# Two mixing layers, then recurrent, state-space, attention and MLP branches

A Trainium2 kernel in Tile, and a series of changes to it. Each change is traced through the code, then its result is given.

The kernel runs `first_half`, two layers that mix Fourier, pooling and four-head latent attention, and then `second_half`, whose four branches, gated embedding and MLP end in eight output tiles. Most float32 matmul operands are split into a high and a low float32r tile, and `mm3` adds three products per term in a PSUM bank. Most SBUF tiles come from tags of fixed size (`s` 29, `t` 11, `w` 6, `l` 2) and matmul outputs from single PSUM banks of tag `b`. In `attend`, the score steps of one head are interleaved with the `output` steps of earlier query groups and with `keys` for the next head and `values` for heads 2 and 3. Tile derives every semaphore from the tile accesses and gives a slot at a tile's first write, in code order within a tag.

## The inputs

The reference program's inputs, by name, type and shape:

~~~text
x: float32 [1, 1024, 1024]
meta_tokens: float32 [16, 1024]
norm_w: float32 [2, 1024]
w_in: float32 [2, 1024, 2240]
fourier_w: float32 [2, 4, 64, 64]
pool_w: float32 [2, 4, 64, 64]
pool_scale: float32 [2, 256]
q_norm_w: float32 [2, 384]
w_uq: float32 [2, 384, 768]
kv_norm_w: float32 [2, 256]
w_ukv: float32 [2, 256, 1024]
w_out: float32 [2, 1024, 1024]
final_norm_w: float32 [1024]
p_2: float32 [1, 1, 1024, 256]
w_in_2: float32 [1, 1024, 6916]
s5_lambda_re_2: float32 [1, 16, 64]
s5_lambda_im_2: float32 [1, 16, 64]
s5_log_dt_2: float32 [1, 16]
s5_b_re_2: float32 [1, 16, 64, 16]
s5_b_im_2: float32 [1, 16, 64, 16]
s5_c_re_2: float32 [1, 16, 16, 64]
s5_c_im_2: float32 [1, 16, 16, 64]
s5_d_2: float32 [1, 16, 16]
s5_glu_w_2: float32 [1, 256, 256]
s5_glu_b_2: float32 [1, 256]
fox_f_bias_2: float32 [1, 4]
rwkv_mu_2: float32 [1, 1024]
rwkv_w0_2: float32 [1, 256]
rwkv_w2_2: float32 [1, 64, 256]
rwkv_a0_2: float32 [1, 256]
rwkv_a2_2: float32 [1, 64, 256]
rwkv_g2_2: float32 [1, 128, 256]
rwkv_k_k_2: float32 [1, 256]
rwkv_k_a_2: float32 [1, 256]
rwkv_r_k_2: float32 [1, 4, 64]
rwkv_lnx_g_2: float32 [1, 256]
rwkv_lnx_b_2: float32 [1, 256]
w_branch_2: float32 [1, 4, 256, 1024]
w_out_2: float32 [1, 1024, 1024]
ln1_g_2: float32 [1, 1024]
ln1_b_2: float32 [1, 1024]
mlp_w1_2: float32 [1, 1024, 4096]
mlp_w2_2: float32 [1, 4096, 1024]
ple_w_2: float32 [1, 256, 1024]
ple_gate_w_2: float32 [1, 1024, 1024]
ln2_g_2: float32 [1, 1024]
ln2_b_2: float32 [1, 1024]
~~~

## The kernel

This version passes the check below. Parts that the changes do not touch are left out, as marked.

~~~python
import math
from contextlib import ExitStack, contextmanager
import numpy as np
import concourse.bacc as bacc
import concourse.bass as bass
import concourse.tile as tile
from concourse import bass_utils, mybir
from concourse.masks import make_identity
from concourse._compat import with_exitstack
F32 = mybir.dt.float32
F32R = mybir.dt.float32r
AF = mybir.ActivationFunctionType
ALU = mybir.AluOpType
AX = mybir.AxisListType
PSUM = bass.MemoryType.PSUM
DRAM = bass.MemoryType.DRAM
P = 128
NM = 16
L1 = 1040
LP = 1044
CH = 348
W = 1048
NCHUNK = [(0, 348), (348, 348), (696, 348)]
TCHUNK = [(0, 512), (512, 512)]
KT = 116
TURN = (6.28125, 0.001934051513671875, 1.2556659146094242e-06)
PI_BELOW = 3.1415925
ALPHA = 2.0**0.25
SPILLED = (0, 2)
MLP_CHUNKS = (6, 6, 5, 5, 5, 5)
NSLOT = 29
NTEMP = 11
NWEIGHT = 6
NLOAD = 2
class Core:
    def __init__(self, ctx, tc):
        self.tc = tc
        self.nc = tc.nc
        self.pool = ctx.enter_context(tc.tile_pool(name="slots", bufs=NSLOT))
        self.cp = ctx.enter_context(tc.tile_pool(name="consts", bufs=1))
        self.psum = ctx.enter_context(tc.tile_pool(name="banks", bufs=8, space=PSUM))
        self.dr = ctx.enter_context(tc.tile_pool(name="spill", bufs=1, space=DRAM))
        self.n = 0
        self.filler, self.debt = None, 0.0
        nc = self.nc
        self.ident = self.cp.tile([P, P], F32, name="ident")
        make_identity(nc, self.ident)
        self.ones = self.cp.tile([P, P], F32, name="ones")
        nc.vector.memset(self.ones, 1.0)
        self.eps = {}
        for v in (1e-6, 1e-5, 64e-5, 0.0):
            self.eps[v] = self.cp.tile([P, 1], F32, name=self.nm("eps"))
            nc.vector.memset(self.eps[v], v)
    @contextmanager
    def phase(self, name):
        old = self.cp
        with self.tc.tile_pool(name=name, bufs=1) as self.cp:
            yield
        self.cp = old
    def nm(self, s):
        self.n += 1
        return f"{s}_{self.n}"
    def slot(self, s, dt=F32):
        return self.pool.tile([P, W], dt, tag="s", name=self.nm(s), bufs=NSLOT)
    def temp(self, s, dt=F32):
        return self.pool.tile([P, W], dt, tag="t", name=self.nm(s), bufs=NTEMP)
    def side(self, s, dt=F32):
        return self.pool.tile([P, W], dt, tag="l", name=self.nm(s), bufs=NLOAD)
    def bank(self, s):
        return self.psum.tile([P, 512], F32, tag="b", name=self.nm(s), bufs=8)
    def load(self, s, ap):
        t = self.side(s)
        self.nc.sync.dma_start(out=t[:, : ap.shape[-1]], in_=ap)
        return t
    def feed(self, us):
        self.debt += us
        while self.filler is not None and self.debt > 0:
            t = next(self.filler, None)
            if t is None:
# ... lines 80 to 84 left out
    def split(self, hi, lo, src):
        nc = self.nc
        nc.scalar.copy(hi, src)
        nc.vector.tensor_tensor(lo, src, hi.bitcast(F32), ALU.subtract)
    def split_new(self, s, src, n, new=None):
        new = new or self.slot
        hi = new(s + "h", F32R)
        lo = new(s + "l", F32R)
        self.split(hi[:, :n], lo[:, :n], src[:, :n])
        return hi, lo
    def weight(self, s, ap):
        part, k, m = ap.shape
        n = k * m
        new = lambda x, dt: self.pool.tile([P, 1040], dt, tag="w", name=self.nm(x), bufs=NWEIGHT)
        raw, hi, lo = new(s, F32), new(s + "h", F32R), new(s + "l", F32R)
        self.nc.sync.dma_start(out=raw[:part, :n].rearrange("p (k m) -> p k m", k=k), in_=ap)
        self.split(hi[:part, :n], lo[:part, :n], raw[:part, :n])
        return (
            hi[:part, :n].rearrange("p (k m) -> p k m", k=k),
            lo[:part, :n].rearrange("p (k m) -> p k m", k=k),
        )
    def mm3(self, out, a, b, start, stop):
        mm = self.nc.tensor.matmul
        mm(out, a[0], b[0], start=start, stop=False)
        mm(out, a[0], b[1], start=False, stop=False)
        mm(out, a[1], b[0], start=False, stop=stop)
    def proj(self, w, x, chunks, evac, off=0):
        wh, wl = w
        for c, (lo, n) in enumerate(chunks):
            o = self.bank("pj")[: wh.shape[2], :n]
            t = slice(off + lo, off + lo + n)
            for k, (xh, xl) in enumerate(x):
                self.mm3(o, (wh[:, k, :], wl[:, k, :]), (xh[:, t], xl[:, t]), k == 0, k == len(x) - 1)
            evac(c, lo, n, o)
    def proj_side_by_side(self, ws, x, chunks, evacs, off=0, before=None):
        outs = [[self.bank("pj")[: w[0].shape[2], :n] for _, n in chunks] for w in ws]
        for k in range(len(x)):
            xh, xl = x[k]
            for (wh, wl), out in zip(ws, outs):
                for o, (lo, n) in zip(out, chunks):
                    t = slice(off + lo, off + lo + n)
                    self.mm3(o, (wh[:, k, :], wl[:, k, :]), (xh[:, t], xl[:, t]), k == 0, k == len(x) - 1)
        if before is not None:
            before()
        for out, evac in zip(outs, evacs):
            for c, (lo, n) in enumerate(chunks):
                evac(c, lo, n, out[c])
    def squares(self, tiles, n, off=0):
        nc = self.nc
        acc = None
        for t in tiles:
            sq = self.temp("sq")
            nc.scalar.activation(sq[:, :n], t[:, off : off + n], AF.Square)
            if acc is None:
                acc = sq
            else:
                nc.vector.tensor_tensor(acc[:, :n], acc[:, :n], sq[:, :n], ALU.add)
        return acc
    def inv_root(self, dst, acc, n, d, eps, floor=None, heads=None):
        nc = self.nc
        e = 1 if heads is None else 2
        m = P if n % P == 0 else KT
        nt = n // m
        r = self.cp.tile([P, 2 * 9], F32, tag="ir", name=self.nm("ir"), bufs=2)
        ps = self.bank("ms")
        for j in range(nt):
            rhs = self.ones[:, 0:1] if heads is None else heads
            nc.tensor.matmul(ps[:m, j * e : (j + 1) * e], acc[:, j * m : (j + 1) * m], rhs, start=True, stop=True)
        nc.scalar.activation(r[:m, : nt * e], ps[:m, : nt * e], AF.Sqrt, bias=self.eps[eps][:m], scale=1.0 / d)
        if floor is not None:
            nc.vector.tensor_scalar(r[:m, : nt * e], r[:m, : nt * e], floor, None, ALU.max)
        nc.vector.reciprocal(r[:m, : nt * e], r[:m, : nt * e])
        per = 512 // m
        for j0 in range(0, nt, per):
            ps = self.bank("mb")
            k = min(per, nt - j0)
            for j in range(j0, j0 + k):
                o = ps[:, (j - j0) * m : (j - j0 + 1) * m]
                col = r[:m, j * e : (j + 1) * e]
                lhs = col.to_broadcast([m, P]) if e == 1 else col.unsqueeze(2).to_broadcast([m, 2, 64])
                nc.tensor.matmul(o, lhs, self.ident[:m, :m], start=True, stop=True)
            nc.scalar.copy(dst[:, j0 * m : j0 * m + k * m], ps[:, : k * m])
class Fourier:
    def __init__(self, c, a, l):
# ... lines 169 to 173 left out
        self.cw = c.cp.tile([P, 512], F32, name=c.nm("fcw"), tag="fcw")
# ... lines 175 to 186 left out
    def fold(self, x):
# ... lines 188 to 195 left out
        f = [fo[:, i * 261 : (i + 1) * 261] for i in range(4)]
        for i, (src, op) in enumerate(((p_, ALU.add), (m_, ALU.subtract), (p_, ALU.subtract), (m_, ALU.add))):
            nc.vector.tensor_tensor(f[i][:, 0:260], src[:, 0:260], src[:, 520:260:-1], op)
            if i in (0, 3):
                nc.vector.tensor_copy(f[i][:, 260:261], src[:, 260:261])
            else:
                nc.vector.memset(f[i][:, 260:261], 0.0)
        self.folds.append(f)
    def finish(self, gate):
        c, nc, a = self.c, self.c.nc, self.a
        y = [c.temp("fy") for t in range(2)]
        for par in range(2):
            z01 = (c.temp("fzh", F32R), c.temp("fzl", F32R))
            z2 = c.temp("fz2", F32R)
            z = [(z01[0][:, :512], z01[1][:, :512]), (z01[0][:, 512:1024], z01[1][:, 512:1024]), (z2[:, :512], z2[:, 512:1024])]
            tabs = []
            for n in range(3):
                tb = c.temp("ftb", F32R)
                nc.gpsimd.dma_start(out=tb[:87, :1048], in_=a["fourier_tab"][par, n])
                tabs.append(tb)
            for n in range(3):
                ps = c.bank("fz")
                for s in range(2):
                    for t in range(2):
                        nc.tensor.matmul(
                            ps[:87, s * 256 + t * P : s * 256 + (t + 1) * P],
                            self.folds[t][par * 2 + s][:, n * 87 : (n + 1) * 87],
                            self.cw[:, (t * 2 + s) * P : (t * 2 + s + 1) * P],
                            start=True,
                            stop=True,
                        )
                c.split(z[n][0][:87], z[n][1][:87], ps[:87])
            for t in range(2):
                pab = [c.bank("fab"), c.bank("fab")]
                for s in range(2):
                    zs = slice(s * 256 + t * P, s * 256 + (t + 1) * P)
                    th, tl = slice(s * 262, (s + 1) * 262), slice(524 + s * 262, 524 + (s + 1) * 262)
                    for n in range(3):
                        c.mm3(
                            pab[s][:, :262],
                            (z[n][0][:87, zs], z[n][1][:87, zs]),
                            (tabs[n][:87, th], tabs[n][:87, tl]),
# ... lines 238 to 240 left out
                b = c.cp.tile([P, 262], F32, name=c.nm("fb"), tag="fb", bufs=1)
                nc.scalar.copy(b, pab[1][:, :262])
                pa = pab[0]
                yt = y[t]
                if par == 0:
# ... lines 246 to 250 left out
        for t in range(2):
            nc.gpsimd.tensor_tensor(gate[t][:, :L1], gate[t][:, :L1], y[t][:, :L1], ALU.mult)
            nc.vector.memset(gate[t][:, L1:LP], 0.0)
def pool_prep(c, t, x, pconst):
    nc = c.nc
    xp, s, s2 = c.temp("pxp"), c.temp("ps"), c.temp("ps2")
    if t == 0:
        pad = 4
        nc.vector.memset(xp[:, 0:pad], 0.0)
        nc.vector.memset(xp[:, pad + L1 : W], 0.0)
        nc.scalar.copy(xp[:, pad : pad + L1], x[:, :L1])
        nc.vector.memset(s[:, 0:1], 0.0)
        nc.vector.tensor_tensor(s[:, 1:W], xp[:, 0 : W - 1], xp[:, 1:W], ALU.add)
        nc.vector.tensor_copy(s2[0:64, pad : pad + L1], s[0:64, pad : pad + L1])
        nc.vector.tensor_tensor(
            s2[64:128, pad : pad + L1], s[64:128, pad - 1 : pad - 1 + L1], s[64:128, pad + 1 : pad + 1 + L1], ALU.add
        )
        off = pad
    else:
        nc.vector.tensor_tensor(s2[:, 1:L1], x[:, 0 : L1 - 1], x[:, 1:L1], ALU.add)
        nc.vector.tensor_copy(s2[:, 0:1], x[:, 0:1])
        nc.vector.tensor_copy(s2[:, L1 : L1 + 1], x[:, L1 - 1 : L1])
# ... lines 273 to 283 left out
    y = c.slot("py")
    nc.vector.memset(y[:, L1:LP], 0.0)
    nc.vector.scalar_tensor_tensor(
        y[:, 8 : L1 - 8],
        s2[:, off + 8 : off + L1 - 8],
        pconst[:, t * 17 + 16 : t * 17 + 17],
        x[:, 8 : L1 - 8],
        ALU.mult,
        ALU.subtract,
    )
    for q, (u, v) in enumerate(((0, 8), (L1 - 8, L1))):
        k = t * 17 + q * 8
        nc.vector.tensor_tensor(y[:, u:v], s2[:, off + u : off + v], pconst[:, k : k + 8], ALU.mult)
        nc.vector.tensor_tensor(y[:, u:v], y[:, u:v], x[:, u:v], ALU.subtract)
    return y
def pool_finish(c, a, l, ys, gate, pscale):
    nc = c.nc
    w = c.weight("pw", a["pool_w"][l])
    for t in range(2):
        x = c.split_new("py", ys[t], LP, c.temp)
        g = gate[t]
        def evac(i, lo, n, ps, g=g, t=t):
            nc.vector.scalar_tensor_tensor(
                g[:, lo : lo + n], ps, pscale[:, t : t + 1], g[:, lo : lo + n], ALU.mult, ALU.mult
            )
        c.proj((w[0][:, t : t + 1, :], w[1][:, t : t + 1, :]), [x], NCHUNK, evac)
def rope(c, dst, src, n, tab):
    nc = c.nc
    sh = c.temp("rsh")
    nc.vector.stream_shuffle(sh[:, :n], src[:, :n], [(i + 16) % 32 for i in range(32)])
    nc.gpsimd.tensor_tensor(sh[:, :n], sh[:, :n], tab[1][:, :n], ALU.mult)
    nc.vector.tensor_tensor(dst[:, :n], src[:, :n], tab[0][:, :n], ALU.mult)
    nc.vector.tensor_tensor(dst[:, :n], dst[:, :n], sh[:, :n], ALU.add)
class Mla:
    SCALE = (128 + 64) ** -0.5
    def __init__(self, c, a, l, last):
        self.c, self.a, self.l = c, a, l
        if last:
            q, g = [(NM + i * P, P) for i in range(8)], 2
        else:
            q, g = [(i * KT, KT) for i in range(9)], 3
        self.groups = [q[i : i + g] for i in range(0, len(q), g)]
    def normed(self, ts, w, d):
        c, nc = self.c, self.c.nc
        r = c.temp("r")
        c.inv_root(r, c.squares(ts, LP), LP, d, 1e-6)
        for i, t in enumerate(ts):
            nc.vector.scalar_tensor_tensor(t[:, :LP], t[:, :LP], w[:, i : i + 1], r[:, :LP], ALU.mult, ALU.mult)
        return ts
    def prepare_keys(self, ckv, kr, kvw):
        c = self.c
        self.kvn = [c.split_new("kn", t, LP) for t in self.normed(ckv, kvw, 256)]
        tab = (c.load("cos", self.a["rope_cos"]), c.load("sin", self.a["rope_sin"]))
        kro = c.temp("kro")
        rope(c, kro, kr, LP, tab)
        self.kr = c.split_new("kr", kro, LP)
    def prepare_queries(self, cq, qw):
        c = self.c
        self.qn = [c.split_new("qn", t, LP, c.temp) for t in self.normed(cq, qw, 384)]
        self.tab = (c.load("cos", self.a["rope_cos"]), c.load("sin", self.a["rope_sin"]))
    def queries(self):
        c, nc, a, l = self.c, self.c.nc, self.a, self.l
        scale = self.SCALE
        self.qrope, self.q = {}, {}
        def rotary(pr):
            wq = c.weight("wqr", a["w_q"][l, 4 + pr])
            qr = c.temp("qr")
            def evac_qr(i, lo, n, ps):
                nc.scalar.activation(qr[:, lo : lo + n], ps, AF.Copy, scale=scale)
            c.proj(wq, self.qn, NCHUNK, evac_qr)
            qro = c.temp("qro")
            rope(c, qro, qr, LP, self.tab)
            for e in range(2):
                q2 = c.slot("q2", F32R)
                me, ot = (slice(0, 64), slice(64, 128)) if e == 0 else (slice(64, 128), slice(0, 64))
                nc.scalar.copy(q2[me, :LP], qro[me, :LP])
                nc.vector.tensor_tensor(q2[ot, :LP], qro[me, :LP], q2[me, :LP].bitcast(F32), ALU.subtract)
                self.qrope[2 * pr + e] = (q2, me)
        def plain(h):
            wq = c.weight("wq", a["w_q"][l, h])
            qh, ql = c.slot("qh", F32R), c.slot("ql", F32R)
            def evac_q(i, lo, n, ps):
                nc.scalar.activation(qh[:, lo : lo + n], ps, AF.Copy, scale=scale)
                nc.vector.scalar_tensor_tensor(
                    ql[:, lo : lo + n], ps, scale, qh[:, lo : lo + n].bitcast(F32), ALU.mult, ALU.subtract
                )
            c.proj(wq, self.qn, NCHUNK, evac_q)
            self.q[h] = (qh, ql)
        for pr in range(2):
            rotary(pr)
            plain(2 * pr)
            plain(2 * pr + 1)
        self.qn = None
    def values(self, pr, vt):
        c, l = self.c, self.l
        wv = c.weight("wv", self.a["w_v"][l, pr])
        s = [c.slot("v", F32R) for _ in range(5)]
        for kt in range(9):
            ps = c.bank("v")
            ts = slice(kt * KT, (kt + 1) * KT)
            for k in range(2):
                kh, kl = self.kvn[k]
                c.mm3(ps[:KT, :256], (kh[:, ts], kl[:, ts]), (wv[0][:, k, :], wv[1][:, k, :]), k == 0, k == 1)
            if kt < 8:
                o = (kt % 4) * 256
                hi, lo = s[kt // 4][:KT, o : o + 256], s[2 + kt // 4][:KT, o : o + 256]
            else:
                hi, lo = s[4][:KT, 0:256], s[4][:KT, 256:512]
            c.split(hi, lo, ps[:KT, :256])
            vt.append((hi, lo))
            yield
    def keys(self, h, out):
        c = self.c
        wk = c.weight("wk", self.a["w_k"][self.l, h])
        new = c.slot if h % 2 == 0 else c.side
        kh, kl = new("kh", F32R), new("kl", F32R)
        out[h] = (kh, kl)
        for lo, n in NCHUNK:
            t = slice(lo, lo + n)
            ps = c.bank("k")
            for k in range(2):
                xh, xl = self.kvn[k]
                c.mm3(ps[:, :n], (wk[0][:, k, :], wk[1][:, k, :]), (xh[:, t], xl[:, t]), k == 0, k == 1)
            c.split(kh[:, t], kl[:, t], ps[:, :n])
            yield
    def scores(self, h, k, q0, n, tiles):
        c, nc = self.c, self.c.nc
        (qh, ql), (kh, kl), (krh, krl), (q2, me) = self.q[h], k, self.kr, self.qrope[h]
        qs = slice(q0, q0 + n)
        mx = c.cp.tile([P, 8], F32, name=c.nm("mx"), tag="mx", bufs=12)
        parts = []
        for x, (lo, m) in enumerate(NCHUNK):
            m = min(m, L1 - lo)
            ks = slice(lo, lo + m)
            o = c.bank("sc")[:n, :m]
            c.mm3(o, (qh[:, qs], ql[:, qs]), (kh[:, ks], kl[:, ks]), True, False)
            nc.tensor.matmul(o, q2[:, qs], krh[:, ks], start=False, stop=False)
            nc.tensor.matmul(o, q2[me, qs], krl[me, ks], start=False, stop=True)
            nc.vector.tensor_reduce(mx[:n, x : x + 1], o, AX.X, ALU.max)
            parts.append((ks, o))
            if x == 2:
                nc.vector.tensor_reduce(mx[:n, 3:4], mx[:n, 0:3], AX.X, ALU.max, negate=True)
                p = c.temp("p")
                nc.vector.memset(p[:n, L1:LP], 0.0)
                for x, (ks, o) in enumerate(parts):
                    nc.scalar.activation(p[:n, ks], o, AF.Exp, bias=mx[:n, 3:4], accum_out=mx[:n, 4 + x : 5 + x])
                nc.vector.tensor_reduce(mx[:n, 7:8], mx[:n, 4:7], AX.X, ALU.add)
                nc.vector.reciprocal(mx[:n, 7:8], mx[:n, 7:8])
                tiles.append((p, mx))
            yield
    def output(self, h, vt, grp, tiles, gate):
        c, nc = self.c, self.c.nc
        gn = sum(n for _, n in grp)
        g0 = grp[0][0]
        kb = 512 // gn
        per = W // gn // kb * kb
        pts = {}
        ps = c.bank("rb")
        x = 0
        for (_, n), (p, mx) in zip(grp, tiles):
            nc.tensor.matmul(ps[:, x : x + n], mx[:n, 7:8].to_broadcast([n, P]), c.ident[:n, :n], start=True, stop=True)
            x += n
        nc.vector.tensor_tensor(gate[:, g0 : g0 + gn], ps[:, :gn], gate[:, g0 : g0 + gn], ALU.mult)
        yield
        po = None
        def transposes(b):
            kts = list(range(b * kb, min(9, (b + 1) * kb)))
            if kts[0] % per == 0:
                pts["hl"] = (c.temp("pth", F32R), c.temp("ptl", F32R))
            hi, lo = pts["hl"]
            pt = c.bank("pt")
            x = 0
            for kt in kts:
                for (q0, n), (p, mx) in zip(grp, tiles):
                    nc.tensor.transpose(pt[:KT, x : x + n], p[:n, kt * KT : (kt + 1) * KT], c.ident[:n, :n])
                    x += n
            o = (kts[0] % per) * gn
            c.split(hi[:KT, o : o + x], lo[:KT, o : o + x], pt[:KT, :x])
            for j, kt in enumerate(kts):
                pts[kt] = (hi[:KT, o + j * gn : o + (j + 1) * gn], lo[:KT, o + j * gn : o + (j + 1) * gn])
        def product(b):
            for kt in range(b * kb, min(9, (b + 1) * kb)):
                vh, vl = vt[kt]
                vs = slice((h % 2) * P, (h % 2) * P + P)
                c.mm3(po[:, :gn], (vh[:, vs], vl[:, vs]), pts.pop(kt), kt == 0, kt == 8)
        nb = -(-9 // kb)
        d = 2
        for b in range(nb + d):
            if b < nb:
                transposes(b)
            if b >= d:
                if po is None:
                    po = c.bank("po")
                product(b - d)
            if b == nb + d - 1:
                nc.vector.tensor_tensor(gate[:, g0 : g0 + gn], po[:, :gn], gate[:, g0 : g0 + gn], ALU.mult)
            yield
    def attend(self, gate, late):
        ks, vts = {}, {0: [], 1: []}
        self.queries()
        for _ in self.keys(0, ks):
            pass
        for _ in self.values(0, vts[0]):
            pass
        lag = 3
        work, waiting = [], []
        slot = 0
        credit = 0.0
        for h in range(4):
            for gi, grp in enumerate(self.groups):
                side = []
                if gi == len(self.groups) - 1 and h < 3:
                    side.append(self.keys(h + 1, ks))
                if (h, gi) == (2, 0):
                    side.append(self.values(1, vts[1]))
                if h == 3:
                    side.append(late(gi))
                tiles = []
                nb = -(-9 // (512 // sum(n for _, n in grp)))
                rate = (nb + 3) / (3 * len(grp))
                for q0, n in grp:
                    for _ in self.scores(h, ks[h], q0, n, tiles):
                        slot += 1
                        while waiting and waiting[0][0] <= slot:
                            work.append(waiting.pop(0)[1])
                        credit = min(credit + rate, 3.0) if work else 0.0
                        while work and credit >= 1.0:
                            if next(work[0], 0) == 0:
                                work.pop(0)
                                continue
                            credit -= 1.0
                        for _ in range(2 if (h, gi) == (2, 0) else 1):
                            if side and next(side[0], 0) == 0:
                                side.pop(0)
                waiting.append((slot + lag, self.output(h, vts[h // 2], grp, tiles, gate[h])))
                for s in side:
                    for _ in s:
                        pass
        for g in work + [w for _, w in waiting]:
            for _ in g:
                pass
def first_half(c, a, vec, pconst):
# ... lines 526 to 528 left out
    for l in range(2):
        last = l == 1
        nw = vec[:, l * 8 : l * 8 + 8]
        v0 = 24 + l * 7
        qw, kvw, pscale = vec[:, v0 : v0 + 3], vec[:, v0 + 3 : v0 + 5], vec[:, v0 + 5 : v0 + 7]
        hx = []
        acc = None
        def normed_part(t, k, w, n, hx):
# ... lines 537 to 541 left out
            )
            hx.append((hi, lo))
            square(t, n)
        def square(t, n):
# ... lines 546 to 550 left out
            else:
                nc.vector.tensor_tensor(acc[:, :n], acc[:, :n], sq[:, :n], ALU.add)
        ws = []
        if l == 0:
            for k in range(8):
# ... lines 556 to 565 left out
        r = c.cp.tile([P, LP], F32, name=c.nm("r"), tag="r", bufs=1)
# ... lines 567 to 569 left out
            def evac(i, lo, n, ps):
                nc.vector.tensor_tensor(t[:, lo : lo + n], ps, r[:, lo : lo + n], ALU.mult)
                if silu:
                    nc.scalar.activation(t[:, lo : lo + n], t[:, lo : lo + n], AF.Silu)
# ... lines 574 to 578 left out
        mspill = c.dr.tile([4, P, LP], F32, name=f"mspill{l}")
# ... lines 580 to 609 left out
        def split_mix(k, t):
            hi, lo = c.slot("mh", F32R), c.slot("ml", F32R)
            c.split(hi[:, lo0 : lo0 + n0], lo[:, lo0 : lo0 + n0], t[:, lo0 : lo0 + n0])
            mx[k] = (hi, lo)
        def late(gi):
            for k in range(7):
                if k // 3 == gi:
                    split_mix(k, c.load("mx", mspill[k]) if k < 4 else gate[k - 4])
                    yield
# ... lines 619 to 624 left out
        spill = c.dr.tile([8, P, LP], F32, name=f"spill{l}") if not last else None
# ... lines 626 to 629 left out
            def evac(i, lo, n, ps):
                nc.vector.tensor_tensor(n_[:, lo : lo + n], ps, t[:, lo0 + lo : lo0 + lo + n], ALU.add)
# ... lines 632 to 648 left out
def attn_consts(c, a):
    t = c.cp.tile([P, 896], F32R, name="attn_const")
# ... lines 651 to 658 left out
class Heads:
    def __init__(self, c, project, wv, h, fox, consts, f_bias=None):
# ... lines 661 to 666 left out
        ff = c.cp.tile([P, 32], F32, name=c.nm("ff"), tag="ff", bufs=1) if fox else None
# ... lines 668 to 683 left out
    def pair(self, p):
# ... lines 685 to 688 left out
        kl = c.slot("kl", F32R)
        def evac_q(i, lo, n, ps):
            t = slice(lo, lo + n)
            for e in range(2):
# ... lines 693 to 697 left out
        def evac_k(i, lo, n, ps):
            t = slice(lo, lo + n)
            for e in range(2):
                me, ot = half[e], half[1 - e]
                nc.scalar.copy(ks[e][me, t], ps[me])
                nc.scalar.copy(ks[e][ot, t], ps[me])
                nc.vector.tensor_tensor(kl[me, t], ps[me], ks[e][me, t].bitcast(F32), ALU.subtract)
# ... lines 705 to 707 left out
        return [((qs[e], half[e]), (ks[e], kl)) for e in range(2)]
    def forget(self, ff, bias):
        c, nc = self.c, self.c.nc
        x, e, u, l = c.temp("fx"), c.temp("fe"), c.temp("fu"), c.temp("fl")
# ... lines 712 to 751 left out
    def weights(self, qk, h, i):
# ... lines 753 to 755 left out
        if self.fox:
            mx = c.cp.tile([P, 6], F32, name=c.nm("mx"), tag="mx", bufs=8)
# ... lines 758 to 780 left out
    def output(self, h, tiles, ptiles, y):
        c, nc = self.c, self.c.nc
        g0, gn = tiles[0], len(tiles) * P
        nk = tiles[-1] + 1
        po = c.bank("po")
        pts = {}
        def transposes(b):
            if b % 2 == 0:
                pts["hl"] = (c.temp("pth", F32R), c.temp("ptl", F32R))
            hi, lo = pts["hl"]
            pt = c.bank("pt")
            x = 0
            o = (b % 2) * 512
            for kt in range(2 * b, min(nk, 2 * b + 2)):
                x0 = x
                for i, p in zip(tiles, ptiles):
                    if kt <= i:
                        nc.tensor.transpose(pt[:, x : x + P], p[:, kt * P : (kt + 1) * P], c.ident)
                        x += P
                pts[kt] = (hi[:, o + x0 : o + x], lo[:, o + x0 : o + x], gn - (x - x0))
            c.split(hi[:, o : o + x], lo[:, o : o + x], pt[:, :x])
        def product(b):
            for kt in range(2 * b, min(nk, 2 * b + 2)):
                (ph, pl, q0), (vh, vl) = pts.pop(kt), self.v[kt]
                vs = slice(h * 64, h * 64 + 64)
                ps = po[:64, q0:gn]
                nc.tensor.matmul(ps, vh[:, vs], ph, start=(kt == 0), stop=False)
                nc.tensor.matmul(ps, vl[:, vs], ph, start=False, stop=False)
                nc.tensor.matmul(ps, vh[:, vs], pl, start=False, stop=(kt == nk - 1))
        nb = -(-nk // 2)
        d = 2
        for b in range(nb + d):
            if b < nb:
                transposes(b)
            if b >= d:
                product(b - d)
            yield
        nc.scalar.copy(y[h // 2][(h % 2) * 64 : (h % 2) * 64 + 64, g0 * P : g0 * P + gn], po[:64, :gn])
        yield
    def attend(self, y):
        pending, left = None, 0
        for h in range(4):
            if h % 2 == 0:
                qk = self.pair(h // 2)
            for tiles in ((6, 7), (4, 5), (2, 3), (0, 1)):
                ptiles = []
                for j, i in enumerate(tiles):
                    ptiles.append(self.weights(qk[h % 2], h, i))
                    if pending is not None:
                        share = -(-left // (len(tiles) - j))
                        for _ in range(share):
                            next(pending, None)
                        left -= share
                pending = self.output(h, tiles, ptiles, y)
                left = tiles[-1] // 2 + 1 + 3
        for _ in pending:
            pass
# ... lines 838 to 845 left out
class Rwkv:
    DEC = math.exp(-0.5)
    def __init__(self, c, a, project, vec, consts):
        self.c, self.a, self.project, self.vec, self.k = c, a, project, vec, consts
        nc = c.nc
        self.wa2 = c.cp.tile([P, 512], F32, name="wa2")
# ... lines 852 to 860 left out
        def evac(i, lo, n, ps):
            nc.scalar.copy(t[:, 1 + lo : 1 + lo + n], ps)
# ... lines 863 to 868 left out
    def headsum(self, src, evac):
        c, nc = self.c, self.c.nc
        for lo in (0, 512):
            ps = c.bank("hs")
            nc.tensor.matmul(ps, self.k["bd64"], src[:, lo : lo + 512], start=True, stop=True)
            evac(slice(lo, lo + 512), ps)
    def prepare(self, p):
        c, nc, vec = self.c, self.c.nc, self.vec
        col = lambda n: vec[n][:, p : p + 1]
        T = slice(0, 1024)
# ... lines 879 to 896 left out
        self.lam = c.cp.tile([P, 16], F32, name=c.nm("lam"), tag="lam", bufs=2)
# ... lines 898 to 960 left out
    def half(self, p, i, z, y):
# ... lines 962 to 997 left out
        def tokens(src, dst):
            ps = c.bank("tt")
            for b in range(4):
                nc.tensor.transpose(ps[:, b * P : (b + 1) * P], src(b), c.ident)
            dst(ps)
# ... lines 1003 to 1005 left out
        def to_rhs(ps):
            v = ps.rearrange("p (b e k) -> p b e k", b=4, e=2)
            for e in range(2):
                nc.scalar.copy(m4(rhs, P)[:, :, e, he[e]], v[:, :, e, :])
        tokens(lambda b: a4[:, b, 0, :], to_rhs)
        V = lambda b, e: vb[:, b * P + e * 64 : b * P + e * 64 + 64]
# ... lines 1012 to 1028 left out
        def lower(t, ps):
            for o, mk in ((n16, "m_16"), (n32, "m_32")):
                nc.vector.tensor_tensor(q4(o[:, t]), q4(ps), K[mk].unsqueeze(1).to_broadcast([P, 4, P]), ALU.mult)
# ... lines 1032 to 1074 left out
        for j in range(8):
# ... lines 1076 to 1085 left out
            nz = c.cp.tile([P, 64], F32, name=c.nm("z"), tag="z", bufs=4)
# ... lines 1087 to 1104 left out
    def norm(self, p, y):
        c, nc, vec = self.c, self.c.nc, self.vec
        T = slice(0, 1024)
# ... lines 1108 to 1122 left out
    def run(self, out):
        c = self.c
        for p in range(2):
# ... lines 1126 to 1128 left out
            for i in range(2):
                k = 2 * p + i
                self.dgather = c.dr.tile([8, 8, 16, 16], F32, name=f"dg{k}")
                self.dscatter = c.dr.tile([8, 8, 16, 16], F32, name=f"ds{k}")
# ... lines 1133 to 1135 left out
class S5:
    T = 128
# ... lines 1138 to 1146 left out
    def parameters(self):
        c, nc, a = self.c, self.c.nc, self.a
        v, g = nc.vector, nc.gpsimd
        TT = v.tensor_tensor
        par = c.cp.tile([P, 24], F32, name="s5par", tag="s5par", bufs=1)
        nc.sync.dma_start(out=par, in_=a["s5_par"])
        lre, lim, ldt = (par[:, 8 * i : 8 * i + 8] for i in range(3))
        sm = c.cp.tile([P, 128], F32, name="s5sm", tag="s5sm", bufs=1)
# ... lines 1155 to 1214 left out
        T = self.T
# ... lines 1216 to 1218 left out
        C, S, M, X = tv(cosT), tv(sinT), tv(magT), tv(tm)
# ... lines 1220 to 1235 left out
    def run(self, y, dcol):
        c, nc = self.c, self.c.nc
        v, g = nc.vector, nc.gpsimd
        T = self.T
        carry = [None, None]
        for k in range(1024 // T):
            for s in range(2):
                tok = slice(k * T, (k + 1) * T)
                half = slice(s * 512, s * 512 + 512)
                C, S = self.C[:, half], self.S[:, half]
# ... lines 1246 to 1276 left out
                if k + 1 < 1024 // T:
                    nc_ = c.cp.tile([P, 8], F32, name=c.nm("scar"), tag="scar", bufs=4)
# ... lines 1279 to 1305 left out
            def evac(i, lo, n, ps):
                t = slice(lo, lo + n)
                nc.scalar.activation(sg[:, t], ps, AF.Sigmoid, bias=bcol[:, s : s + 1])
            c.proj(w, yx, TCHUNK, evac)
            nc.vector.tensor_tensor(y[s][:, :1024], y[s][:, :1024], sg[:, :1024], ALU.mult)
def second_half(c, a, x2, vec2, out):
    nc = c.nc
    T = slice(0, 1024)
    hx = [c.split_new("x", x2[k], 1024) for k in range(8)]
    del x2[:]
    def project(f, evac):
        c.proj(c.weight("w2", a["w_in_2"][f]), hx, TCHUNK, evac)
    yd = c.dr.tile([4, 2, P, 1024], F32, name="branches")
    gd = c.dr.tile([2, 8, P, 1024], F32, name="gates")
    def keep(n):
        def put(p, y):
            nc.sync.dma_start(out=yd[n, p], in_=y[:, T])
        return put
    def gate(n, f, new):
        s = new("gate")
        project(18 + 8 * n + f, lambda i, lo, m, ps: nc.scalar.activation(s[:, lo : lo + m], ps, AF.Sigmoid))
        return s
    with c.phase("rwkv"):
        Rwkv(c, a, project, vec2, rwkv_consts(c, a)).run(keep(2))
    with c.phase("s5"):
        y = [c.slot("ys") for _ in range(2)]
        s5 = S5(c, a, project, None)
        s5.run(y, vec2["s5_d"])
        s5.gate(y, vec2["s5_b"])
        for p in range(2):
            keep(0)(p, y[p])
        del s5, y
    for i, n in enumerate(SPILLED):
        for f in range(8):
            s = gate(n, f, c.temp)
            nc.sync.dma_start(out=gd[i, f], in_=s[:, T])
    with c.phase("heads"):
        k = attn_consts(c, a)
        for n, fox in ((1, True), (3, False)):
            y = [c.slot("yh") for _ in range(2)]
            Heads(c, project, a["w_fv" if fox else "w_sv"], hx, fox, k, vec2["fox"]).attend(y)
            for p in range(2):
                keep(n)(p, y[p])
            del y
    merged = [None] * 8
    for n in (0, 2, 1, 3):
        yx = []
        for p in range(2):
            t = c.load("yb", yd[n, p])
            yx.append(c.split_new("yb", t, 1024))
        for f in range(8):
            s = c.load("gs", gd[SPILLED.index(n), f]) if n in SPILLED else gate(n, f, c.slot)
            first = merged[f] is None
            if first:
                merged[f] = c.temp("mg")
            t = merged[f] if first else c.slot("mt")
            def evac(i, lo, m, ps):
                o = slice(lo, lo + m)
                nc.vector.tensor_tensor(t[:, o], ps, s[:, o], ALU.mult)
            c.proj(c.weight("wb", a["w_branch"][n, f]), yx, TCHUNK, evac)
            if not first:
                nc.gpsimd.tensor_tensor(merged[f][:, T], merged[f][:, T], t[:, T], ALU.add)
    mx = []
    for k in range(8):
        mx.append(c.split_new("mg", merged[k], 1024, c.slot if k < 6 else c.temp))
        merged[k] = None
    del merged
    def residual(f, t, lo, m, ps, add):
        o = slice(lo, lo + m)
        for j in range(2):
            nc.vector.scalar_tensor_tensor(
                t[:, o], hx[f][j][:, o].bitcast(F32), ALPHA, ps if j == 0 else t[:, o], ALU.mult, ALU.add
            )
    hs = []
    for f in range(8):
        t = c.temp("r1")
        c.proj(c.weight("wo2", a["w_out_2"][f]), mx, TCHUNK, lambda i, lo, m, ps: residual(f, t, lo, m, ps, None))
        hs.append(t)
    del mx
    layer_norm(c, hs, vec2["ln1_g"], vec2["ln1_b"])
    hx = []
    for f in range(8):
        hx.append(c.split_new("h1", hs[f], 1024))
    del hs
    px = []
    for k in range(2):
        t = c.load("p", a["p"][k])
        px.append(c.split_new("p", t, 1024))
    acc = []
    for f in range(8):
        s = c.slot("pg")
        c.proj(
            c.weight("wpg", a["ple_gate"][f]),
            hx,
# ... lines 1400 to 1403 left out
        def evac(i, lo, m, ps):
            o = slice(lo, lo + m)
            nc.vector.tensor_tensor(t[:, o], ps, s[:, o], ALU.mult)
            residual(f, t, lo, m, t[:, o], None)
        c.proj(c.weight("wp", a["ple_w"][f]), px, TCHUNK, evac)
        acc.append(t)
    del px
    f0 = 0
# ... lines 1412 to 1415 left out
            def evac(i, lo, m, ps):
                o = slice(lo, lo + m)
                b = c.temp("ge")
                r, q = b[:, 0:m], b[:, 512 : 512 + m]
                nc.scalar.activation(r, ps, AF.Relu)
                nc.vector.tensor_tensor(q, ps, r, ALU.mult)
                c.split(hi[:, o], lo_[:, o], q)
# ... lines 1423 to 1426 left out
            def evac(i, lo, m, ps):
                o = slice(lo, lo + m)
                nc.vector.tensor_tensor(t[:, o], ps, t[:, o], ALU.add)
# ... lines 1430 to 1433 left out
    for f in range(8):
        nc.sync.dma_start(out=out[f], in_=acc[f][:, T])
def layer_norm(c, ts, g, b):
    nc = c.nc
    for lo in (0, 512):
# ... lines 1439 to 1454 left out
def _cols(v):
    return np.ascontiguousarray(np.asarray(v).reshape(-1, P).T)
def _wtiles(w, groups):
    w = np.asarray(w)
    k = w.shape[0] // P
    out = []
    for g in groups:
        out.append(w[:, g].reshape(k, P, len(g)).transpose(1, 0, 2))
    return np.ascontiguousarray(np.stack(out))
ROPE_PERM = np.concatenate([np.arange(0, 16), np.arange(32, 48), np.arange(16, 32), np.arange(48, 64)])
def _blockdiag(w):
    w = np.asarray(w)
    out = np.zeros((P, 2, P), w.dtype)
    for t in range(2):
        for e in range(2):
            out[e * 64 : e * 64 + 64, t, e * 64 : e * 64 + 64] = w[2 * t + e]
    return out
def _round12(x):
    m, e = np.frexp(x)
    hi = np.ldexp(np.rint(m * 4096) / 4096, e)
    return hi.astype(np.float32), (x - hi).astype(np.float32)
def first_constants():
# ... lines 1477 to 1513 left out
    return {
        "fourier_tab": np.ascontiguousarray(ft),
        "fourier_cs": cs.astype(np.float32),
        "rope_cos": np.ascontiguousarray(np.tile(rc, (2, 1)).astype(np.float32)),
        "rope_sin": np.ascontiguousarray(np.tile(rs, (2, 1)).astype(np.float32)),
# ... lines 1519 to 1576 left out
def _vtiles(w):
    return np.ascontiguousarray(w.reshape(2, 4, P, -1).transpose(0, 2, 1, 3))
# ... lines 1579 to 1612 left out
def second_layout(w):
# ... lines 1614 to 1622 left out
    return {
# ... lines 1624 to 1626 left out
        "rwkv_lora": np.ascontiguousarray(lora),
        "vec2": np.ascontiguousarray(np.concatenate([_cols(w[n]) for _, n in VEC2] + [bias], 1)),
        "w_branch": np.stack([_wtiles(w["w_branch"][n], oc) for n in range(4)]),
        "w_out_2": _wtiles(w["w_out"], oc),
# ... lines 1631 to 1638 left out
def load_vec2(c, ap):
    t = c.cp.tile([P, sum(VEC2_COLS) + 1], F32, name="vec2")
    c.nc.sync.dma_start(out=t, in_=ap)
    vec, x = {}, 0
    for (n, _), w in zip(VEC2, VEC2_COLS):
        vec[n] = t[:, x : x + w]
        x += w
    vec["fox"] = t[:4, x : x + 1]
    return vec
IN_NAMES = (
    "x vec w_in fourier_w pool_w w_q w_k w_v w_out fourier_tab fourier_cs rope_cos rope_sin pool_const "
    "w_in_2 w_fv w_sv rwkv_lora vec2 w_branch w_out_2 ple_gate ple_w p mlp_w1 mlp_w2 s5_par s5_bc s5_glu "
    "attn_const rwkv_const"
).split()
@with_exitstack
def tile_network(ctx: ExitStack, tc: tile.TileContext, *aps):
    a, out = dict(zip(IN_NAMES, aps)), aps[-1]
    c = Core(ctx, tc)
    nc = c.nc
    vec2 = load_vec2(c, a["vec2"])
    with c.phase("mixing"):
        vec = c.cp.tile([P, 38], F32, name="vec")
        nc.sync.dma_start(out=vec, in_=a["vec"])
        pconst = c.cp.tile([P, 34], F32, name="pconst")
        nc.sync.dma_start(out=pconst, in_=a["pool_const"])
        x2 = first_half(c, a, vec, pconst)
    second_half(c, a, x2, vec2, out)
def kernel(**inputs):
    first = {k: v for k, v in inputs.items() if not k.endswith("_2")}
    second = {k[:-2]: v for k, v in inputs.items() if k.endswith("_2")}
    host = {**first_layout(**first), **second_layout(second)}
    nc = bacc.Bacc("TRN2", target_bir_lowering=False, num_devices=1)
    arrays, args = {}, []
    for name in IN_NAMES:
        v = np.ascontiguousarray(host[name])
        arrays[f"in_{name}_dram"] = v
        args.append(nc.dram_tensor(f"in_{name}_dram", v.shape, mybir.dt.from_np(v.dtype), kind="ExternalInput").ap())
    args.append(nc.dram_tensor("out_0_dram", (8, P, 1024), F32, kind="ExternalOutput").ap())
    with tile.TileContext(nc) as tc:
        tile_network(tc, *args)
    r = bass_utils.run_bass_kernel_spmd(nc, [arrays], core_ids=[0])
    y = r.results[0]["out_0_dram"].reshape(1024, 1024)
    return np.ascontiguousarray(y.T)[None]
~~~

## The check

Each version is built for the chip and then run in the instruction-level simulator with its race detector on. The run must end, and the outputs must be finite and agree with the reference within bounds. A version can fail by a data race (a PSUM bank conflict among them), a semaphore race, a deadlock, NaN or inf, wrong values, a read of memory that it has not written, or a refusal by the build. The simulator fills memory that was never written with NaN and refuses most reads of bytes that still belong to an earlier tile. Tile gives a tile its slot at its first write; tiles of one tag take their slots in the order in which the code first writes them, while other ready work may be reordered; a deadlock over slots is found when the kernel is built.

## Change 1, to the kernel above

This one passes the check and is taken as given; a later change starts from it.

~~~diff
--- before.py
+++ after.py
@@ -57,6 +57,11 @@
         with self.tc.tile_pool(name=name, bufs=1) as self.cp:
             yield
         self.cp = old
+    @contextmanager
+    def banks(self, wide, single):
+        with self.tc.tile_pool(name=f"pw{self.n}", bufs=1, space=PSUM) as self.psum:
+            self.wide, self.single = wide, single
+            yield
     def nm(self, s):
         self.n += 1
         return f"{s}_{self.n}"
~~~

## Change 2, on top of change 1

~~~diff
--- before.py
+++ after.py
@@ -38,7 +38,6 @@
         self.nc = tc.nc
         self.pool = ctx.enter_context(tc.tile_pool(name="slots", bufs=NSLOT))
         self.cp = ctx.enter_context(tc.tile_pool(name="consts", bufs=1))
-        self.psum = ctx.enter_context(tc.tile_pool(name="banks", bufs=8, space=PSUM))
         self.dr = ctx.enter_context(tc.tile_pool(name="spill", bufs=1, space=DRAM))
         self.n = 0
         self.filler, self.debt = None, 0.0
@@ -72,7 +71,9 @@
     def side(self, s, dt=F32):
         return self.pool.tile([P, W], dt, tag="l", name=self.nm(s), bufs=NLOAD)
     def bank(self, s):
-        return self.psum.tile([P, 512], F32, tag="b", name=self.nm(s), bufs=8)
+        return self.psum.tile([P, 512], F32, tag="b", name=self.nm(s), bufs=self.single)
+    def bank3(self, s):
+        return self.psum.tile([P, 3, 512], F32, tag="b3", name=self.nm(s), bufs=self.wide)
     def load(self, s, ap):
         t = self.side(s)
         self.nc.sync.dma_start(out=t[:, : ap.shape[-1]], in_=ap)
@@ -113,16 +114,22 @@
         mm(out, a[0], b[0], start=start, stop=False)
         mm(out, a[0], b[1], start=False, stop=False)
         mm(out, a[1], b[0], start=False, stop=stop)
+    def outputs(self, m, chunks):
+        if len(chunks) == 3:
+            t = self.bank3("pj")
+            return [t[:m, c, :n] for c, (_, n) in enumerate(chunks)]
+        return [self.bank("pj")[:m, :n] for _, n in chunks]
     def proj(self, w, x, chunks, evac, off=0):
         wh, wl = w
+        out = self.outputs(wh.shape[2], chunks) if len(chunks) == 3 else None
         for c, (lo, n) in enumerate(chunks):
-            o = self.bank("pj")[: wh.shape[2], :n]
+            o = out[c] if out else self.bank("pj")[: wh.shape[2], :n]
             t = slice(off + lo, off + lo + n)
             for k, (xh, xl) in enumerate(x):
                 self.mm3(o, (wh[:, k, :], wl[:, k, :]), (xh[:, t], xl[:, t]), k == 0, k == len(x) - 1)
             evac(c, lo, n, o)
     def proj_side_by_side(self, ws, x, chunks, evacs, off=0, before=None):
-        outs = [[self.bank("pj")[: w[0].shape[2], :n] for _, n in chunks] for w in ws]
+        outs = [self.outputs(w[0].shape[2], chunks) for w in ws]
         for k in range(len(x)):
             xh, xl = x[k]
             for (wh, wl), out in zip(ws, outs):
@@ -218,8 +225,9 @@
                 tb = c.temp("ftb", F32R)
                 nc.gpsimd.dma_start(out=tb[:87, :1048], in_=a["fourier_tab"][par, n])
                 tabs.append(tb)
+            fz = c.bank3("fz")
             for n in range(3):
-                ps = c.bank("fz")
+                ps = fz[:, n, :]
                 for s in range(2):
                     for t in range(2):
                         nc.tensor.matmul(
@@ -231,7 +239,8 @@
                         )
                 c.split(z[n][0][:87], z[n][1][:87], ps[:87])
             for t in range(2):
-                pab = [c.bank("fab"), c.bank("fab")]
+                fab = c.bank3("fab")
+                pab = [fab[:, 0, :], fab[:, 1, :]]
                 for s in range(2):
                     zs = slice(s * 256 + t * P, s * 256 + (t + 1) * P)
                     th, tl = slice(s * 262, (s + 1) * 262), slice(524 + s * 262, 524 + (s + 1) * 262)
@@ -415,25 +424,27 @@
         c, nc = self.c, self.c.nc
         (qh, ql), (kh, kl), (krh, krl), (q2, me) = self.q[h], k, self.kr, self.qrope[h]
         qs = slice(q0, q0 + n)
-        mx = c.cp.tile([P, 8], F32, name=c.nm("mx"), tag="mx", bufs=12)
-        parts = []
-        for x, (lo, m) in enumerate(NCHUNK):
+        sc = c.bank3("sc")
+        nc.vector.memset(sc[:n, 2, L1 - 696 : CH], -1e30)
+        for ci, (lo, m) in enumerate(NCHUNK):
             m = min(m, L1 - lo)
             ks = slice(lo, lo + m)
-            o = c.bank("sc")[:n, :m]
+            o = sc[:n, ci, :m]
             c.mm3(o, (qh[:, qs], ql[:, qs]), (kh[:, ks], kl[:, ks]), True, False)
             nc.tensor.matmul(o, q2[:, qs], krh[:, ks], start=False, stop=False)
             nc.tensor.matmul(o, q2[me, qs], krl[me, ks], start=False, stop=True)
-            nc.vector.tensor_reduce(mx[:n, x : x + 1], o, AX.X, ALU.max)
-            parts.append((ks, o))
-            if x == 2:
-                nc.vector.tensor_reduce(mx[:n, 3:4], mx[:n, 0:3], AX.X, ALU.max, negate=True)
+            if ci == 2:
+                mx = c.cp.tile([P, 3], F32, name=c.nm("mx"), tag="mx", bufs=12)
+                nc.vector.tensor_reduce(mx[:n, 0:1], sc[:n, :, :CH], AX.XY, ALU.max, negate=True)
                 p = c.temp("p")
-                nc.vector.memset(p[:n, L1:LP], 0.0)
-                for x, (ks, o) in enumerate(parts):
-                    nc.scalar.activation(p[:n, ks], o, AF.Exp, bias=mx[:n, 3:4], accum_out=mx[:n, 4 + x : 5 + x])
-                nc.vector.tensor_reduce(mx[:n, 7:8], mx[:n, 4:7], AX.X, ALU.add)
-                nc.vector.reciprocal(mx[:n, 7:8], mx[:n, 7:8])
+                nc.scalar.activation(
+                    p[:n, :LP].rearrange("p (c n) -> p c n", c=3),
+                    sc[:n, :, :CH],
+                    AF.Exp,
+                    bias=mx[:n, 0:1],
+                    accum_out=mx[:n, 1:2],
+                )
+                nc.vector.reciprocal(mx[:n, 2:3], mx[:n, 1:2])
                 tiles.append((p, mx))
             yield
     def output(self, h, vt, grp, tiles, gate):
@@ -446,7 +457,7 @@
         ps = c.bank("rb")
         x = 0
         for (_, n), (p, mx) in zip(grp, tiles):
-            nc.tensor.matmul(ps[:, x : x + n], mx[:n, 7:8].to_broadcast([n, P]), c.ident[:n, :n], start=True, stop=True)
+            nc.tensor.matmul(ps[:, x : x + n], mx[:n, 2:3].to_broadcast([n, P]), c.ident[:n, :n], start=True, stop=True)
             x += n
         nc.vector.tensor_tensor(gate[:, g0 : g0 + gn], ps[:, :gn], gate[:, g0 : g0 + gn], ALU.mult)
         yield
@@ -517,7 +528,7 @@
                                 work.pop(0)
                                 continue
                             credit -= 1.0
-                        for _ in range(2 if (h, gi) == (2, 0) else 1):
+                        for _ in range(2 if h == 1 and gi == len(self.groups) - 1 else 1):
                             if side and next(side[0], 0) == 0:
                                 side.pop(0)
                 waiting.append((slot + lag, self.output(h, vts[h // 2], grp, tiles, gate[h])))
@@ -1666,8 +1677,10 @@
         nc.sync.dma_start(out=vec, in_=a["vec"])
         pconst = c.cp.tile([P, 34], F32, name="pconst")
         nc.sync.dma_start(out=pconst, in_=a["pool_const"])
-        x2 = first_half(c, a, vec, pconst)
-    second_half(c, a, x2, vec2, out)
+        with c.banks(2, 2):
+            x2 = first_half(c, a, vec, pconst)
+    with c.banks(0, 8):
+        second_half(c, a, x2, vec2, out)
 def kernel(**inputs):
     first = {k: v for k, v in inputs.items() if not k.endswith("_2")}
     second = {k[:-2]: v for k, v in inputs.items() if k.endswith("_2")}
~~~

The change replaces the eight-bank PSUM pool with per-phase pools of three-bank and single-bank tiles, and does each score row's maximum and Exp in one instruction. Two things are to be checked: whether the `b3` and `b` slots cover all tiles held at once in `proj_side_by_side` and `output`, and whether the last four columns of `sc` still hold -1e30 when the reduce and Exp read them.

`banks(2, 2)` gives two `b3` tiles of three banks and two `b` tiles, 2 × 3 + 2 = 8 banks. In the version it starts from, `proj_side_by_side` holds one of eight banks per weight and chunk, so a call over the three chunks of `NCHUNK` has at most two weights; these become two `b3` tiles. Every printed use of `TCHUNK` stands in `S5` or `second_half`, under eight `b` slots. In `output`, the `gate` multiply empties `rb` before the first `pt`. `po` keeps one slot from `product(0)` to the last multiply, and `work[0]` is exhausted before the next output starts. Each `pt`, `k` or `v` passes through the other slot, emptied by `c.split`, which takes no bank.

The memset writes columns 344 to 347 of the third bank of `sc`, and the matmuls there write `m` = 344 columns. The Trainium skill, "PSUM — Partial Sum Buffer", states that a starting matmul clears written-bits over the bank while bytes it does not write keep their data. So -1e30 is what the reduce and Exp read: the maximum ignores it, and `p` gets 0 in columns 1040 to 1043. The reciprocal stands in column 2, which `rb` reads.

Verdict: it passes the check.

Result: the version passed the check.

## Change 3, to the kernel above

~~~diff
--- before.py
+++ after.py
@@ -441,7 +441,7 @@
         ps = c.bank("rb")
         x = 0
         for (_, n), (p, mx) in zip(grp, tiles):
-            nc.tensor.matmul(ps[:, x : x + n], mx[:n, 7:8].to_broadcast([n, P]), c.ident[:n, :n], start=True, stop=True)
+            nc.tensor.matmul(ps[:, x : x + n], mx[:n, 2:3].to_broadcast([n, P]), c.ident[:n, :n], start=True, stop=True)
             x += n
         nc.vector.tensor_tensor(gate[:, g0 : g0 + gn], ps[:, :gn], gate[:, g0 : g0 + gn], ALU.mult)
         yield
~~~

The change makes the `rb` matmul in `Mla.output` broadcast column 2 of `mx` instead of column 7. Two things are to be checked: whether column 2 of `mx`, as `scores` fills it, holds the reciprocal of the row's Exp sum, and whether `gate` is multiplied by that reciprocal exactly once for each query row.

In `scores` the loop writes `mx[:n, x : x + 1]` for `x` 0, 1 and 2, so column 2 receives the maximum of the third chunk, key columns 696 to 1039. At `x == 2`, column 3 receives the negated row maximum, columns 4 to 6 the three `accum_out` sums, and column 7 their total and then its `reciprocal`. No later line rewrites column 2. The `rb` matmul therefore broadcasts a raw score maximum, while the reciprocal stays unread in column 7.

That matmul multiplies the broadcast column by `c.ident`, so each partition of `ps` gets one value per query row. `gate[:, g0 : g0 + gn]` is multiplied by `ps` once, in the first step of `output`. The other multiply, in the last step, is by `po`, which sums `p` times the values, and `p` is Exp without a division.

Each query row is thus scaled exactly once, but by a maximum of arbitrary size and sign instead of 1/sum. The numbers stay finite, no row of any of the four heads is normalised, and wrong values reach the output.

Verdict: it gives wrong values.

Result: the version gave wrong values.

~~~text
output 0 (1, 1024, 1024): relative error 1.174e+00 (under 2e-2 is asked for); farthest at (0, 663, 443): 784.53369140625 for -331.1997375488281
~~~

## Change 4, on top of change 2

~~~diff
--- before.py
+++ after.py
@@ -225,9 +225,8 @@
                 tb = c.temp("ftb", F32R)
                 nc.gpsimd.dma_start(out=tb[:87, :1048], in_=a["fourier_tab"][par, n])
                 tabs.append(tb)
-            fz = c.bank3("fz")
             for n in range(3):
-                ps = fz[:, n, :]
+                ps = c.bank("fz")
                 for s in range(2):
                     for t in range(2):
                         nc.tensor.matmul(
@@ -239,8 +238,7 @@
                         )
                 c.split(z[n][0][:87], z[n][1][:87], ps[:87])
             for t in range(2):
-                fab = c.bank3("fab")
-                pab = [fab[:, 0, :], fab[:, 1, :]]
+                pab = [c.bank("fab"), c.bank("fab")]
                 for s in range(2):
                     zs = slice(s * 256 + t * P, s * 256 + (t + 1) * P)
                     th, tl = slice(s * 262, (s + 1) * 262), slice(524 + s * 262, 524 + (s + 1) * 262)
@@ -508,10 +506,11 @@
         for h in range(4):
             for gi, grp in enumerate(self.groups):
                 side = []
-                if gi == len(self.groups) - 1 and h < 3:
-                    side.append(self.keys(h + 1, ks))
-                if (h, gi) == (2, 0):
-                    side.append(self.values(1, vts[1]))
+                if gi == len(self.groups) - 1:
+                    if h < 3:
+                        side.append(self.keys(h + 1, ks))
+                    if h == 1:
+                        side.append(self.values(1, vts[1]))
                 if h == 3:
                     side.append(late(gi))
                 tiles = []
~~~

The change returns the Fourier `fz` and `fab` tiles to single banks and starts `values(1)` in head 1's last group. Two things are to be checked: whether the two `b` slots suffice for both `pab` tiles and the `fz` tiles around them, and whether `values(1)` gets five slots while head 1's queries and `vts[0]` are live, without a circular wait.

Each `fz` tile is one bank: four matmuls fill its 512 columns and `c.split` empties it into temps. Three of them pass in turn through the two `b` slots. Each `pab` pair then needs two slots, 262 columns each, and `nc.scalar.copy(b, pab[1][:, :262])` with the arithmetic on `pa` empties them. No printed line takes a `b` tile while a pair is held. The second pair, and the next `par`'s `fz`, come later in the tag's order, so the earlier tiles never wait on them. Two slots suffice.

For `values(1)`, `kvn`, `kr`, twelve query tiles, the first keys and `vts[0]` make 4 + 2 + 12 + 2 + 5 = 25, held together in the version it starts from. Head 0 has since released three query tiles and two key tiles. `keys(2)` and three `v` tiles use those five. The last two `v` tiles wait for head 1's `qh`, `ql` and `q2`.

Score matmuls release these. They write `sc` from `b3` and need none of the `b` slots that stalled `v` banks hold. The stall starts at `kt` 4, at score step 5, after the group's first Exp at step 3, so at most two `sc` remain for the two `b3` slots and no later Exp has to run first. No circle forms.

Verdict: it passes the check.

Result: the version passed the check.

## Change 5, on top of change 2

~~~diff
--- before.py
+++ after.py
@@ -129,7 +129,7 @@
                 self.mm3(o, (wh[:, k, :], wl[:, k, :]), (xh[:, t], xl[:, t]), k == 0, k == len(x) - 1)
             evac(c, lo, n, o)
     def proj_side_by_side(self, ws, x, chunks, evacs, off=0, before=None):
-        outs = [self.outputs(w[0].shape[2], chunks) for w in ws]
+        outs = [[self.bank("pj")[: w[0].shape[2], :n] for _, n in chunks] for w in ws]
         for k in range(len(x)):
             xh, xl = x[k]
             for (wh, wl), out in zip(ws, outs):
@@ -508,10 +508,11 @@
         for h in range(4):
             for gi, grp in enumerate(self.groups):
                 side = []
-                if gi == len(self.groups) - 1 and h < 3:
-                    side.append(self.keys(h + 1, ks))
-                if (h, gi) == (2, 0):
-                    side.append(self.values(1, vts[1]))
+                if gi == len(self.groups) - 1:
+                    if h < 3:
+                        side.append(self.keys(h + 1, ks))
+                    if h == 1:
+                        side.append(self.values(1, vts[1]))
                 if h == 3:
                     side.append(late(gi))
                 tiles = []
~~~

The change makes `proj_side_by_side` take one single bank per weight and chunk again, and starts `values(1)` in head 1's last group. Two things are to be checked: whether all banks in `outs`, held together through the `k` loop and `before`, fit the `b` slots given by `self.single`, and whether `values(1)` gets five slots while head 1's queries are still read.

`outs` now takes one `bank` per weight and chunk, and a chunk list here has two or three entries. `first_half`, where `ws = []` stands, runs inside `with c.banks(2, 2)`, so tag `b` has two slots. One weight over `NCHUNK` needs three banks and two weights need six; two weights over `TCHUNK` need four.

At `k` = 0 the first two `pj` banks are written and take both slots. The third bank's first matmul, in the same pass of the `k` loop, waits. A slot returns only after an `evac` has read its bank, and the `evac` calls stand after the whole `k` loop and `before()`. The `evac` printed in `first_half` multiplies by the factor `r`; `inv_root`, which makes such a factor from `acc`, takes `ms` and `mb` from tag `b` too, behind the waiting bank. So the third `pj` waits for an `evac`, and the `evac` for work behind that `pj`.

`values(1)` needs five `s` slots in `attend`, against five from head 0 less two for `keys(2)` plus three from head 1. `attend` consumes these projections, so the build deadlocks before it.

Verdict: it deadlocks.

Result: the version deadlocked.

~~~text
DeadlockException: Deadlock detected!
Tile pj_48_179 (needed by I-189, InstMatmult from kernel.py::114) is waiting for a slot of tag 'b' of pool 'pw4' (bufs=2); all of that tag's slots are held by pj_46_177, pj_47_178.
Tile cos_200_1757 (needed by I-1758, InstDMACopy from kernel.py::79) is waiting for a slot of tag 'l' of pool 'slots' (bufs=2); all of that tag's slots are held by cos_78_500, sin_79_502.
Tile wil_59_363 (needed by I-366, InstTensorTensor from kernel.py::94) is waiting for a slot of tag 'w' of pool 'slots' (bufs=6); all of that tag's slots are held by wi_57_361, wih_18_116, wih_58_362, wih_7_93, wil_19_117, wil_8_94.
If the tiles on a line above must be live at the same time, raise bufs= for their tag or give some of them another tag.
  line 1696, in kernel: with tile.TileContext(nc) as tc:
~~~

## Change 6, on top of change 2

~~~diff
--- before.py
+++ after.py
@@ -27,7 +27,7 @@
 PI_BELOW = 3.1415925
 ALPHA = 2.0**0.25
 SPILLED = (0, 2)
-MLP_CHUNKS = (6, 6, 5, 5, 5, 5)
+MLP_CHUNKS = (7, 7, 6, 6, 6)
 NSLOT = 29
 NTEMP = 11
 NWEIGHT = 6
@@ -508,10 +508,11 @@
         for h in range(4):
             for gi, grp in enumerate(self.groups):
                 side = []
-                if gi == len(self.groups) - 1 and h < 3:
-                    side.append(self.keys(h + 1, ks))
-                if (h, gi) == (2, 0):
-                    side.append(self.values(1, vts[1]))
+                if gi == len(self.groups) - 1:
+                    if h < 3:
+                        side.append(self.keys(h + 1, ks))
+                    if h == 1:
+                        side.append(self.values(1, vts[1]))
                 if h == 3:
                     side.append(late(gi))
                 tiles = []
~~~

The change regroups `MLP_CHUNKS` from six chunks of at most six into five of at most seven, and starts `values(1)` in head 1's last group. Two things are to be checked: whether the sixteen `h1` tiles of `hx` and a seven-wide chunk's `hi` and `lo_` tiles fit their slots together, and whether `values(1)` gets five slots while head 1's queries are live.

`hx.append(c.split_new("h1", hs[f], 1024))` runs eight times with the default `c.slot`, so sixteen of the 29 `s` slots hold `h1` tiles, which every MLP chunk reads. A chunk of seven adds fourteen `hi` and `lo_` tiles. Tag `t` has 11 buffers and `l` two, so a tag that holds fourteen must be `s`: 16 + 14 = 30 against 29. A chunk of six needs 28.

`c.split(hi[:, o], lo_[:, o], q)` writes `hi` first. Six pairs bring the count to 28, the seventh `hi` takes the last slot, and the seventh `lo_` waits. The `h1` tiles cannot leave, since later chunks read them. The pairs cannot leave either: the projection added into the eight `acc` tiles sums all seven pairs, and each of its sums needs the seventh `lo_`. Sixteen sums over `TCHUNK` cannot all stand open in eight banks, so no pair reaches its last read.

`values(1)` needs five slots: head 0's five less two for `keys(2)`, plus three that head 1's score matmuls free through `b3`, make six. That place holds; the MLP deadlocks.

Verdict: it deadlocks.

Result: the version deadlocked.

~~~text
DeadlockException: Deadlock detected!
Tile gl_3218_21257 (needed by I-21293, InstTensorTensor from kernel.py::94) is waiting for a slot of tag 's' of pool 'slots' (bufs=29); all of that tag's slots are held by gh_3163_20848, gh_3172_20916, gh_3181_20984, gh_3190_21052, gh_3199_21120, gh_3208_21188, gh_3217_21256, gl_3164_20849, gl_3173_20917, gl_3182_20985, gl_3191_21053, gl_3200_21121, gl_3209_21189, h1h_3045_20116, h1h_3047_20120, h1h_3049_20124, h1h_3051_20128, h1h_3053_20132, h1h_3055_20136, h1h_3057_20140, h1h_3059_20144, h1l_3046_20117, h1l_3048_20121, h1l_3050_20125, h1l_3052_20129, h1l_3054_20133, h1l_3056_20137, h1l_3058_ [cut]
[cut]
~~~
